# A change to a kernel

A Trainium2 kernel in raw Bass. Each change is traced through the code before it is run; then its result is given, and at the end why.

## The inputs

From the reference program:

~~~python
D_MODEL = 1024
BATCH = 1
SEQ = 1024
DEPTH = 1
DEC_BATCH = 8
DEC_SEQ = 8
PAST_LEN = 8192
PAGE_SIZE = 128
D_MIX = D_MODEL
RG_WIDTH = D_MIX // 2
RG_HEADS = 8
RG_HEAD_DIM = RG_WIDTH // RG_HEADS
CONV_WIDTH = 4
RG_C = 8.0
GLA_WIDTH = D_MIX - RG_WIDTH
GLA_HEADS = 4
GLA_DV = GLA_WIDTH // GLA_HEADS
GLA_DK = GLA_DV // 2
GLA_KEY_WIDTH = GLA_HEADS * GLA_DK
GLA_GATE_RANK = 16
GLA_GATE_NORMALIZER = 16.0
GLA_CHUNK = 32
D_FF = 2816
N_MEM = 256
XA_HEADS = 4
XA_HEAD_DIM = D_MODEL // XA_HEADS
EPS = 1e-6
OFF_RG_X = 0
OFF_RG_Y = OFF_RG_X + RG_WIDTH
OFF_Q = OFF_RG_Y + RG_WIDTH
OFF_K = OFF_Q + GLA_KEY_WIDTH
OFF_V = OFF_K + GLA_KEY_WIDTH
OFF_G = OFF_V + GLA_WIDTH
OFF_A = OFF_G + GLA_WIDTH
D_IN = OFF_A + GLA_GATE_RANK
kernel_name = "hymba_rglru_gla_macaron_memxattn_step"
~~~

The reference program's inputs, by name, type and shape:

~~~text
x_prompt: float32 [1, 1024, 1024]
x_sample: float32 [8, 8, 1024]
cache_mem_k: float32 [8, 256, 4, 256]
cache_mem_v: float32 [8, 256, 4, 256]
state_conv: float32 [8, 3, 512]
state_rglru: float32 [8, 512]
state_gla: float32 [8, 4, 64, 128]
mem_prompt: float32 [1, 256, 1024]
ffn1_norm: float32 [1024]
ffn1_w_gate: float32 [1024, 2816]
ffn1_w_up: float32 [1024, 2816]
ffn1_w_down: float32 [2816, 1024]
mix_norm: float32 [1024]
w_in: float32 [1024, 2576]
conv_w: float32 [4, 512]
conv_b: float32 [512]
rg_w_a: float32 [8, 64, 64]
rg_b_a: float32 [8, 64]
rg_w_x: float32 [8, 64, 64]
rg_b_x: float32 [8, 64]
rg_lambda: float32 [512]
rg_out_norm: float32 [512]
gla_w_a2: float32 [16, 256]
gla_b_a2: float32 [256]
gla_out_norm: float32 [128]
w_out: float32 [1024, 1024]
xattn_norm: float32 [1024]
mem_norm: float32 [1024]
w_cq: float32 [1024, 1024]
w_ck: float32 [1024, 1024]
w_cv: float32 [1024, 1024]
w_co: float32 [1024, 1024]
ffn2_norm: float32 [1024]
ffn2_w_gate: float32 [1024, 2816]
ffn2_w_up: float32 [1024, 2816]
ffn2_w_down: float32 [2816, 1024]
final_norm: float32 [1024]
~~~

## The kernel

This version passes the check below. Parts that the changes do not touch are left out, as marked.

~~~python
from contextlib import ExitStack
import concourse.bass as bass
from concourse import mybir
P = 128
D = 1024
KT = D // P
FF = 2816
FT = FF // P
SEQ, NSEQ, TS = 1024, 8, 8
SAMPLE = NSEQ * TS
TOK = SEQ + SAMPLE
MEM = 256
# ... lines 13 to 17 left out
NS = [384, 384, 320]
NMAX = 384
# ... lines 20 to 26 left out
GAINS = {"ffn1": 0, "mix": 8, "mem": 16, "xan": 24, "ffn2": 32, "fin": 40}
# ... lines 28 to 31 left out
NV = 88
# ... lines 33 to 51 left out
    return (s % 2, s // 2) if first else (s // 3, s % 3)
class Norm:
    def __init__(self, kind, n, groups, rows, N, outs):
        self.kind, self.n, self.groups, self.rows, self.N, self.outs = kind, n, groups, rows, N, outs
# ... lines 56 to 62 stand in the diff
        a = Norm(kind, n, 1, 4, NS[n], 1)
    elif kind == "glo":
        a = Norm(kind, n, 4, 1, NS[n], 1)
    elif kind == "mem":
        a = Norm(kind, n, 1, 8, MEM, 2)
    elif kind == "fin":
# ... lines 69 to 72 left out
    before = list(NORMS.values())
    a.quads = a.groups * a.rows // 4
    a.sq0 = sum(b.quads for b in before)
    a.sum0 = sum(b.quads for b in before if b.rows > 1)
    a.out0 = sum(b.outs for b in before)
    NORMS[kind, n] = a
for _k in [("ffn1", 0), ("ffn1", 1), ("ffn1", 2), ("mix", 0), ("mix", 1), ("rgo", 0), ("glo", 0), ("mix", 2), ("rgo", 1),
# ... lines 80 to 85 stand in the diff
def _turn(*key, full=True):
# ... lines 87 to 93 stand in the diff
        _next[ring] += 1
    TURN[key] = (b, _used[b], _filled[b])
    _used[b] += 1
    _filled[b] += full
def _spread_turns(kind, n):
    for g in range(NORMS[kind, n].groups):
# ... lines 100 to 114 left out
for _n in range(3):
    _norm_turns("ffn1", _n)
_norm_turns("mix", 0)
for _n in range(3):
# ... lines 119 to 151 left out
for _n in range(3):
# ... lines 153 to 190 left out
for _n in range(3):
    _norm_turns("fin", _n)
LAST_BANKS = [0, 2, 4, 5]
def program(nc, a, out):
# ... lines 195 to 197 left out
    with ctx:
# ... lines 199 to 206 left out
        sq, o = at("sq", [P, 4, NMAX], o)
        cst, o = at("cst", [P, NC_A], o)
        vec, o = at("vec", [P, NV], o)
        rgc, o = at("rgc", [P, 8, 4], o)
        st, o = at("st", [P, 2, 2, 12], o)
# ... lines 212 to 215 left out
        w_hi_sb, w_lo_sb, raw = w_sb[:, 0], w_sb[:, 1], w_raw[:, 1]
# ... lines 217 to 225 left out
        a_hi, a_lo = [None] * 3, [None] * 3
# ... lines 227 to 230 left out
        frow, _ = at("frow", [P, 4, TOK], o)
# ... lines 232 to 241 left out
        S, _ = at("S", [P, 8, 2, P], hole_hi)
# ... lines 243 to 268 left out
        B, _ = at("B", [P, 2, NMAX], o)
        I, _ = at("I", [P, 4, NMAX], o + 4 * 4 * NMAX)
# ... lines 271 to 273 left out
        E_, _ = at("E_", [P, 2, NMAX], q)
        T_, _ = at("T_", [P, 4, NMAX], o + 4 * 4 * NMAX)
# ... lines 276 to 311 left out
        ps = ctx.enter_context(nc.psum_tensor("ps", [P, 8, 512], F32))
# ... lines 313 to 315 left out
        def sem(name):
            return ctx.enter_context(nc.semaphore(name))
        raw_in = [sem(f"raw_in{k}") for k in range(6)]
        x_in = [sem(f"x_in{n}") for n in range(3)]
        const_in, mix_in, mem_in, state_in, s0_in = [sem(k) for k in ("const_in", "mix_in", "mem_in", "state_in", "s0_in")]
        kc_in = [sem(f"kc_in{k}") for k in range(6)]
        stored, states_stored, y_stored = sem("stored"), sem("states_stored"), sem("y_stored")
        w_hi, w_lo = sem("w_hi"), sem("w_lo")
        stage_in, stage_out = [sem(f"stage_in{k}") for k in range(3)], [sem(f"stage_out{k}") for k in range(3)]
        stage_hi, stage_lo = sem("stage_hi"), sem("stage_lo")
        gu_done, silu_done, h_done, hhi_done, hid_done = [sem(k) for k in ("gu_done", "silu_done", "h_done", "hhi_done", "hid_done")]
        down_done, x_added = sem("down_done"), sem("x_added")
# ... lines 328 to 333 stand in the diff
        scaled, normed = sem("scaled"), sem("normed")
        sel_done = sem("sel_done")
        bank_full = [sem(f"bank_full{b}") for b in range(8)]
        bank_free = [sem(f"bank_free{b}") for b in range(8)]
        dve_chain, act_chain = sem("dve_chain"), sem("act_chain")
        lam_done, pads_done = sem("lam_done"), sem("pads_done")
        taps_in, taps_out = sem("taps_in"), sem("taps_out")
        conv_done, mult_ready, rg_out = sem("conv_done"), sem("mult_ready"), sem("rg_out")
        decay_done, root_mult, y_done = sem("decay_done"), sem("root_mult"), sem("y_done")
        soft_done, eneg_done, edb_done, silug_done = [sem(k) for k in ("soft_done", "eneg_done", "edb_done", "silug_done")]
        b_out, db_out = sem("b_out"), sem("db_out")
        max_done, pr_done, ohi_done = sem("max_done"), sem("pr_done"), sem("ohi_done")
        maxs_done, ss_done, sv_done = sem("maxs_done"), sem("ss_done"), sem("sv_done")
        block = ctx.enter_context(nc.Block())
        def bank(*key):
            return ps[:, TURN[key][0], :]
        def fill_wait(eng, *key):
# ... lines 351 to 353 left out
        def full_wait(eng, *key):
            b, _, filled = TURN[key]
            eng.wait_ge(bank_full[b], filled + 1)
        def filled(ins, *key):
            ins.then_inc(bank_full[TURN[key][0]], 1)
        def release(ins, *key):
            ins.then_inc(bank_free[TURN[key][0]], 1)
        def read_wait(eng, *key):
            b, used, _ = TURN[key]
            eng.wait_ge(bank_free[b], used + 1)
        def tokens(n):
            return slice(OFFS[n], OFFS[n] + NS[n])
# ... lines 366 to 374 left out
        def wait_source(eng, kind, n):
            if kind == "ffn1":
                eng.wait_ge(x_in[n], 16)
# ... lines 378 to 381 left out
            elif kind == "glo":
                for t in range(TT):
                    for e in range(2):
                        read_wait(eng, "o", n, t, e)
# ... lines 386 to 397 left out
            v = bank("ot", 2, q)[:, b % 2 * MEM:(b % 2 + 1) * MEM].rearrange("p (c h t) -> p h c t", c=2, h=HEADS)
            return v[:, :, :, TS * (b % 4):TS * (b % 4) + TS]
        def squares(kind, n, q):
            if kind == "fin":
# ... lines 402 to 407 stand in the diff
        def pair_halves(kind, n, i):
            hi, lo = (xh[n], xl[n]) if kind == "mix" else (a_hi[n], a_lo[n])
            return hi[:, 2 * i:2 * i + 2, 0:NS[n]], lo[:, 2 * i:2 * i + 2, 0:NS[n]]
        def rows_apart(kind, n):
            return kind in ("ffn1", "fin") or kind == "ffn2" and n > 0
        @block.sync
        def _(sp):
            def load_x_half(h, done):
                sp.dma_start(x[:, 4 * h:4 * h + 4, tokens(0)], a["x"].rearrange("(k p) t -> p k t", p=P)[:, 4 * h:4 * h + 4, tokens(0)])\
                  .then_inc(done, 16)
# ... lines 418 to 424 stand in the diff
                sp.dma_start(raw[:, k, :], src[k][bass.ds(2 * it + half, 1), :, :].rearrange("a p n -> p (a n)")).then_inc(raw_in[k], 16)
            def stage_load(it, j):
                if not (isinstance(it, int) and it == 0 and j < 3):
# ... lines 428 to 434 left out
            def ffn_loads(f):
                G, X = f * GATE_UP_STEPS, f * DOWNS
                for k in range(6):
                    if f and k < RING:
                        sp.wait_ge(tile_done, MIX_TILES - RING + k + 1)
# ... lines 440 to 445 stand in the diff
                def body(it, first):
                    if f == 0:
                        for j in range(3):
                            stage_load(it, j)
                    sp.wait_ge(gu_done, G + 6 * it + (5 if first else 3))
# ... lines 451 to 457 left out
                    sp.wait_ge(gu_done, G + 6 * it + 6)
# ... lines 459 to 472 left out
            def cache_loads():
                for i in range(6, 2 * NSEQ):
                    b = (i - 6) % NSEQ
                    if b % 2:
                        full_wait(sp, "sc" if i - 6 < NSEQ else "pv", 2, 2, b // 2)
# ... lines 478 to 483 left out
            for t in range(MIX_TILES):
# ... lines 485 to 512 left out
                if t == FIRST["memk", 0] + 7:
                    for b in range(NSEQ):
                        read_wait(sp, "kvs", b)
                    read_wait(sp, "kv", 2, 1, 3)
# ... lines 517 to 528 left out
            def store_y(n, rows):
                sp.dma_start(out["y"].rearrange("(k p) t -> p k t", p=P)[:, rows, tokens(n)], yb[:, rows, tokens(n)]).then_inc(y_stored, 16)
            for n in range(3):
                sp.wait_ge(normed, NORMS["fin", n].out0 + 1)
# ... lines 533 to 536 left out
                read_wait(sp, "rb", "fin", n, 0)
# ... lines 538 to 540 left out
        def _(pool):
            def low(slot_, count):
                pool.wait_ge(w_hi, count)
                nc.gpsimd.tensor_tensor(w_lo_sb[:, slot_, :], raw[:, slot_, :], w_hi_sb[:, slot_, :].bitcast(F32), ALU.subtract)\
                  .then_inc(w_lo, 1)
            def stage_low(it, j):
                pool.wait_ge(stage_hi, STAGED * it + j + 1)
                nc.gpsimd.tensor_tensor(st_w[:, j % 3, 1, :], st_raw[:, j % 3, 1, :], st_w[:, j % 3, 0, :].bitcast(F32), ALU.subtract)\
                  .then_inc(stage_lo, 1)
# ... lines 550 to 555 stand in the diff
                    low(5, before + 6 * it + 6)
                    if f == 0:
                        for j in range(3):
                            stage_low(it, j)
# ... lines 560 to 567 left out
            def norm_sum(kind, n, q, done):
                p = NORMS[kind, n]
                buf = squares(kind, n, q)
                halves[0] += 1
                pool.wait_ge(squared, p.sq0 + q + 1)
                nc.gpsimd.tensor_tensor(buf[:, 0:2, 0:p.N], buf[:, 0:2, 0:p.N], buf[:, 2:4, 0:p.N], ALU.add).then_inc(pool_half, 1)
                pool.wait_ge(pool_half, halves[0])
                nc.gpsimd.tensor_tensor(buf[:, 0, 0:p.N], buf[:, 0, 0:p.N], buf[:, 1, 0:p.N], ALU.add).then_inc(done, 1)
# ... lines 576 to 602 left out
        def _(act):
            chain = [0]
            def link(ins):
                chain[0] += 1
                ins.then_inc(act_chain, 1)
                act.wait_ge(act_chain, chain[0])
# ... lines 609 to 612 left out
            def ffn_prep(f, it, k):
                before = f * (ITS + (mix_uses if k < RING else 0))
                prep(k, before + it + 1)
# ... lines 616 to 618 left out
            def norm_squares(kind, n, quads=(0, 1)):
                p = NORMS[kind, n]
                for q in quads[:p.quads]:
                    if q == 0:
                        wait_source(act, kind, n)
                    if q == 0:
                        before = [k for k, v in NORMS.items() if v.index == p.index - 1]
                        if before and not rows_apart(*before[0]):
                            act.wait_ge(normed, p.out0)
                    if kind == "ffn1" and n == 0 and q:
                        act.wait_ge(x_half_in, 16)
                    if kind == "fin":
                        if n:
                            act.wait_ge(sq_used, p.sq0 + q - 1)
                    elif kind == "mix" and n == 0 and q:
                        act.wait_ge(hid_done, GATE_UP_STEPS)
                    elif kind == "ffn1" and p.sq0 + q < 5:
                        if p.sq0 + q >= 2:
                            act.wait_ge(sq_used, p.sq0 + q - 1)
                    elif p.sq0 + q:
                        act.wait_ge(sq_used, p.sq0 + q)
                    nc.scalar.activation(squares(kind, n, q)[:, :, 0:p.N], norm_source(kind, n, q), ACT.Square).then_inc(squared, 1)
            def last_squares(lo, hi):
                act.wait_ge(x_added, 2 * DOWNS - KT + hi)
                nc.scalar.activation(last_sq[:, lo:hi, :], x[:, lo:hi, tokens(2)], ACT.Square).then_inc(last_squared, 1)
            def early_table(function, column):
                nc.scalar.activation(st[:, 0, 1, column:column + 1], vec[:, V_EPS:V_EPS + 1], function)
            def norm_root(kind, n):
# ... lines 647 to 649 left out
                else:
                    act.wait_ge(sq_used, p.sq0 + p.quads)
# ... lines 652 to 654 left out
                if kind == "glo":
                    ins = nc.scalar.activation(sq[:, 3, 0:p.N], bank("st", kind, n)[:, 0:p.N], ACT.Sqrt, bias=vec[:, V_EPS:V_EPS + 1],
                                               scale=1.0 / P)
                    release(ins, "st", kind, n)
                    return
                ins = nc.scalar.activation(st[:, p.index % 2, 0, 0:m], bank("st", kind, n)[:, 0:m], ACT.Sqrt, bias=vec[:, V_EPS:V_EPS + 1],
                                           scale=1.0 / (P * p.rows))
                release(ins, "st", kind, n)
            def norm(kind, n):
                norm_squares(kind, n)
                norm_root(kind, n)
            def pair_highs(kind, n):
                for i in range(4):
                    if i < 3:
                        act.wait_ge(rows_out, 3 * PAIRED.index((kind, n)) + i + 1)
# ... lines 670 to 680 stand in the diff
                    nc.scalar.activation(sil[:, s % 2, 0:N], ps[:, 4 + 2 * (s % 2), 0:N], ACT.Silu).then_inc(silu_done, 1)
                def body(it, first, last):
# ... lines 683 to 702 stand in the diff
                        pair_highs(kinds[0], 1)
                        step(q0, 1, first)
                        norm_squares(kinds[0], 2, (1,))
                        ffn_prep(f, it, 4)
                        step(q0, 2, first)
# ... lines 708 to 713 stand in the diff
                            ffn_prep(f, it, k)
                            step(q0, k - 3, first)
# ... lines 716 to 722 stand in the diff
                        norm_squares("fin", 1)
                        step(q0, 4, first)
                        norm_root("fin", 1)
                        early_table(ACT.Silu, 10)
                        step(q0, 5, first)
                        early_table(ACT.Sqrt, 11)
                        last_squares(0, 4)
                        last_squares(4, 6)
                        last_squares(6, 8)
                        norm_root("fin", 2)
                        return
                    if not (first or last):
                        ffn_prep(f, it + 1, 0)
                    step(q0, 4, first)
                    if not last:
                        if first:
                            ffn_prep(f, it + 1, 0)
                        ffn_prep(f, it + 1, 1)
                    step(q0, 5, first)
                    if not last:
                        ffn_prep(f, it + 1, 2)
                        ffn_prep(f, it + 1, 3)
# ... lines 745 to 747 left out
                    else:
                        norm("mix", 0)
                        pair_highs("mix", 0)
                body(0, True, False)
# ... lines 752 to 759 stand in the diff
            lam = vec[:, V_LAM:V_LAM + 4]
            link(nc.scalar.activation(rgc[:, 0, :], lam, ACT.Abs))
            nc.scalar.activation(rgc[:, 1, :], rgc[:, 0, :], ACT.Exp, scale=-1.0).then_inc(lam_done, 1)
            act.wait_ge(lam_done, 2)
            nc.scalar.activation(rgc[:, 3, :], rgc[:, 2, :], ACT.Ln).then_inc(lam_done, 1)
            def rg_gates(n):
                N = NS[n]
                for j in GATES:
                    full_wait(act, "gate", n, j)
# ... lines 769 to 777 left out
                for j in range(8):
                    read_wait(act, "gate", n, j)
# ... lines 780 to 922 left out
        def _(dve):
            chain = [0]
            def link(ins):
                chain[0] += 1
                ins.then_inc(dve_chain, 1)
                dve.wait_ge(dve_chain, chain[0])
            def norm_scale(kind, n):
                p = NORMS[kind, n]
                m = p.groups * p.T
                read_wait(dve, "st", kind, n)
                if p.index >= 2:
                    k2, n2 = list(NORMS)[p.index - 2]
                    full_wait(dve, "rb", k2, n2, NORMS[k2, n2].groups - 1)
                if kind == "glo":
                    nc.vector.reciprocal(sq[:, 3, 0:p.N], sq[:, 3, 0:p.N]).then_inc(scaled, 1)
                    return
                nc.vector.reciprocal(st[:, p.index % 2, 1, 0:m], st[:, p.index % 2, 0, 0:m]).then_inc(scaled, 1)
            def norm_sum(kind, n, q):
                p = NORMS[kind, n]
                dve.wait_ge(squared, p.sq0 + q + 1)
                buf = squares(kind, n, q)
                link(nc.vector.tensor_tensor(buf[:, 0:2, 0:p.N], buf[:, 0:2, 0:p.N], buf[:, 2:4, 0:p.N], ALU.add))
                nc.vector.tensor_tensor(buf[:, 0, 0:p.N], buf[:, 0, 0:p.N], buf[:, 1, 0:p.N], ALU.add).then_inc(summed, 1)
            def norm_head(kind, n, sums=(0, 1)):
                p = NORMS[kind, n]
                if p.rows > 1:
                    for q in sums[:p.quads]:
                        norm_sum(kind, n, q)
                norm_scale(kind, n)
            def norm_rows(kind, n, between=None):
# ... lines 953 to 956 left out
                for half in range(p.groups * p.rows // 4):
# ... lines 958 to 983 left out
                    if kind == "rgo":
                        hi, lo = mo_hi[:, 0:4, 0:N], mo_lo[:, 0:4, 0:N]
                    elif kind == "glo":
                        hi, lo = mo_hi[:, 4:8, 0:N], mo_lo[:, 4:8, 0:N]
                    elif kind in ("ffn1", "ffn2"):
                        hi, lo = a_hi[n][:, rows, :], a_lo[n][:, rows, :]
                    elif kind == "mix":
                        hi, lo = xh[n][:, rows, 0:N], xl[n][:, rows, 0:N]
                    elif kind == "mem":
                        hi, lo = xm_hi[:, rows, :], xm_lo[:, rows, :]
                    else:
                        hi, lo = xq_h[n][:, rows, 0:N], xq_l[n][:, rows, 0:N]
                    link(nc.vector.tensor_copy(hi, src))
                    nc.vector.tensor_tensor(lo, src, hi.bitcast(F32), ALU.subtract).then_inc(normed, 1)
                    dve.wait_ge(normed, p.out0 + half + 1)
                    if between and half == 0:
                        between()
            def pair_scale(kind, n, i):
                p = NORMS[kind, n]
                if i == 0:
                    full_wait(dve, "rb", kind, n, 0)
                if i >= 2:
                    dve.wait_ge(normed, p.out0 + i - 1)
                for r in range(2):
                    c = GAINS[kind] + 2 * i + r
                    ins = nc.vector.scalar_tensor_tensor(out=pair_rows(kind, n, i)[:, r, :], in0=x[:, 2 * i + r, tokens(n)],
                                                         scalar=vec[:, c:c + 1], in1=bank("rb", kind, n, 0)[:, 0:p.N],
                                                         op0=ALU.mult, op1=ALU.mult)
                if i < 3:
                    ins.then_inc(rows_out, 1)
                else:
                    release(ins, "rb", kind, n, 0)
            def pair_low(kind, n, i):
# ... lines 1017 to 1022 stand in the diff
                    if i:
                        pair_low(kind, n, i - 1)
                pair_low(kind, n, 3)
            def fin_rows(n, lo, hi):
                p = NORMS["fin", n]
                for row in range(lo, hi):
                    if row == 0:
                        full_wait(dve, "rb", "fin", n, 0)
# ... lines 1031 to 1033 left out
                    if row == 3:
                        ins.then_inc(normed, 1)
# ... lines 1036 to 1039 left out
            def norm_wait_free(kind, n):
                if kind == "mix" and n == 0:
                    dve.wait_ge(gu_done, GATE_UP_STEPS)
# ... lines 1043 to 1050 left out
            def norm(kind, n):
                norm_head(kind, n)
                norm_wait_free(kind, n)
                norm_rows(kind, n)
            def ffn(f):
                G, X, Q = f * GATE_UP_STEPS, f * DOWNS, 3 * KT
# ... lines 1057 to 1077 stand in the diff
                            dve.wait_ge(hid_done, G + q0 + s - 1)
                        nc.vector.tensor_tensor(hf[:, s % 2, 0:N], sil[:, s % 2, 0:N], ps[:, b + 1, 0:N], ALU.mult).then_inc(h_done, 1)
                        if f or not first:
                            dve.wait_ge(down_done, X + Q * it - Q + KT * (n + 1))
                        dve.wait_ge(h_done, G + q0 + s + 1)
                        nc.vector.tensor_copy(h_hi[ft][:, tokens(n)], hf[:, s % 2, 0:N]).then_inc(hhi_done, 1)
                        dve.wait_ge(hhi_done, G + q0 + s + 1)
# ... lines 1085 to 1088 left out
                    for n in range(3):
                        def add(m):
# ... lines 1091 to 1094 left out
                            nc.vector.scalar_tensor_tensor(out=x[:, m, tokens(n)], in0=ps[:, LAST_BANKS[m % 4] if last and f and n == 2 else m % 4, 0:NS[n]], scalar=0.5,
                                                           in1=x[:, m, tokens(n)], op0=ALU.mult, op1=ALU.add).then_inc(x_added, 1)
# ... lines 1097 to 1486 left out
        def _(pe):
# ... lines 1488 to 1491 left out
            def norm_stats(kind, n, quads=(0, 1)):
                p = NORMS[kind, n]
                dst = bank("st", kind, n)
                for q in quads[:p.quads]:
                    if q == 0:
                        fill_wait(pe, "st", kind, n)
                    if (kind, n) == ("fin", 0):
                        pe.wait_ge(pool_summed, q + 1)
                    elif kind == "fin":
                        pe.wait_ge(summed, NORMS["fin", 0].sum0 + q + 1)
                    elif p.rows > 1:
                        pe.wait_ge(summed, p.sum0 + q + 1)
                    else:
                        pe.wait_ge(squared, p.sq0 + q + 1)
                    if kind == "glo":
                        for g in range(HEADS):
                            ins = nc.tensor.matmul(dst[32 * g:32 * g + 32, 0:p.N], ones[:, 0:32], sq[:, g, 0:p.N], start=True, stop=True)
                        ins.then_inc(sq_used, 1)
                        continue
                    for g in range(p.groups):
                        for t in range(p.T):
                            c = min(t * P, p.N - P)
                            ins = nc.tensor.matmul(dst[:, g * p.T + t:g * p.T + t + 1], squares(kind, n, q)[:, g, c:c + P], ones[:, 0:1],
                                                   start=(q == 0 and g == 0 and t == 0), stop=(q == p.quads - 1), skip_group_check=True)
                    ins.then_inc(sq_used, 1)
# ... lines 1517 to 1527 left out
            def norm_spread(kind, n):
                p = NORMS[kind, n]
                pe.wait_ge(scaled, p.index + 1)
                if kind == "glo":
                    if n == 0:
                        pe.wait_ge(sel_done, 1)
                    for g in range(HEADS):
                        rows = slice(32 * g, 32 * g + 32)
                        fill_wait(pe, "rb", kind, n, g)
                        filled(nc.tensor.matmul(bank("rb", kind, n, g)[:, 0:p.N], sel[rows, 0:1].to_broadcast([32, P]),
                                                sq[rows, 3, 0:p.N], start=True, stop=True), "rb", kind, n, g)
                    return
                for g in range(p.groups):
                    fill_wait(pe, "rb", kind, n, g)
                    for t in range(p.T):
                        w = min(P, p.N - t * P)
                        col = g * p.T + t
                        ins = nc.tensor.matmul(bank("rb", kind, n, g)[:, t * P:t * P + w], st[:, p.index % 2, 1, col:col + 1].to_broadcast([P, P]),
                                               ident[:, P - w:P], start=True, stop=True)
                    filled(ins, "rb", kind, n, g)
            def norm(kind, n):
                norm_stats(kind, n)
                norm_spread(kind, n)
            def ffn(f):
                kinds = (("ffn1", "mix"), ("ffn2", "fin"))[f]
                T0 = f * FFN_TILES
                G, X, Q = f * GATE_UP_STEPS, f * DOWNS, 3 * KT
                def body(it, first, last=False):
# ... lines 1556 to 1567 stand in the diff
                        for u in range(2):
                            w = 2 * ft + u
# ... lines 1570 to 1576 stand in the diff
                                    norm_stats("fin", 0)
                                if f and last and (s, u, k) == (5, 0, 4):
                                    norm_spread("fin", 1)
                                c = slice(k * P, k * P + P)
                                ins = split_mm(ps[:, 4 + 2 * (s % 2) + u, 0:NS[n]], w_hi_sb[:, w, c], w_lo_sb[:, w, c],
# ... lines 1582 to 1588 stand in the diff
                            if f and last and (s, u) == (4, 0):
                                norm_spread("fin", 0)
                    def down(n, m, fts=(0, 1)):
                        b = LAST_BANKS[m % 4] if f and last and n == 2 else m % 4
                        if f and last and n == 2 and m < 4:
                            if 0 in fts and m < 2:
# ... lines 1595 to 1600 stand in the diff
                                           h_hi[ft][:, tokens(n)], h_lo[ft][:, tokens(n)], ft == 0, ft == 1)
                        if 1 in fts:
                            ins.then_inc(down_done, 1)
                    if f and last:
                        for s in range(4):
                            gate_up(s)
                        pe.wait_ge(w_lo, T0 + 6 * it + 6)
# ... lines 1608 to 1630 left out
                    pe.wait_ge(w_lo, T0 + 6 * it + 6)
                    for n in range(3):
                        pe.wait_ge(hid_done, G + 6 * it + (2 * n + 2 if first else 3 + n + 1))
                        for m in range(KT):
                            if last and n == 1 and m == 4:
                                pe.wait_ge(h_done, G + GATE_UP_STEPS)
                                norm_stats("mix", 0, (0,))
                            if last and n == 1 and m == 6:
                                norm_stats("mix", 0, (1,))
                            if last and n == 2 and m == 1:
# ... lines 1641 to 1646 stand in the diff
            def weights_wait(k4, group):
                pe.wait_ge(raw_in[k4], 16 * (ITS + group + 1))
            def tile(t, k4, group, hi, lo, N, norm_of=None, half_of=None, bank_after=None):
                weights_wait(k4, group)
# ... lines 1651 to 1656 left out
                for k in range(KT):
                    if norm_of in PAIRED and k % 2 == 0:
                        pe.wait_ge(normed, NORMS[norm_of].out0 + k // 2 + 1)
                    elif norm_of and norm_of not in PAIRED and k in (0, 4):
                        pe.wait_ge(normed, NORMS[norm_of].out0 + k // 4 + 1)
                    if half_of is not None and k == 4:
                        for i in range(TT):
                            read_wait(pe, "pv", half_of, i, 1)
# ... lines 1665 to 1705 left out
            def low_rank(n):
                N = NS[n]
                fill_wait(pe, "low", n)
                for kk in range(2):
                    for part in (xh[n], xl[n]):
                        first, last = kk == 0 and part is xh[n], kk == 1 and part is xl[n]
# ... lines 1712 to 1752 left out
            def gla_out(n, t):
# ... lines 1754 to 1756 left out
                for e in range(2):
                    fill_wait(pe, "o", n, t, e)
                    read_wait(pe, "at", n, t, e)
# ... lines 1760 to 1763 left out
                if prompt:
                    read_wait(pe, "kv", n, t, 2)
# ... lines 1766 to 1769 left out
                for p in range(2):
                    for at_, width, state in parts:
                        last = p == 1 and at_ + width == w
# ... lines 1773 to 1779 left out
            def gla_sample_kv(lo, hi):
                read_wait(pe, "kdt", 2, 2)
                for b in range(lo, hi):
                    rows = slice(32 * (b // 4), 32 * (b // 4) + 32)
                    fill_wait(pe, "kvs", b)
                    for p in range(2):
                        for e in range(2):
                            ins = nc.tensor.matmul(bank("kvs", b)[64 * e:64 * e + 64, p * P:(p + 1) * P],
# ... lines 1788 to 1794 stand in the diff
                t = FIRST[kind, n] + j
                tile(t, t % RING, t // RING, hi, lo, N, norm_of, half_of, t - 4 if kind == "gla" and j < 7 else None)
            def out_pair(n):
                N = NS[n]
                for half in range(2):
                    for j in range(2):
# ... lines 1801 to 1805 left out
                        elif j == 0:
                            pe.wait_ge(normed, NORMS["glo", n].out0 + 1)
# ... lines 1808 to 2033 left out
def kernel(**inputs):
# ... lines 2035 to 2050 left out
    vectors = np.concatenate([cols(i["ffn1_norm"]), cols(i["mix_norm"]), cols(i["mem_norm"]), cols(i["xattn_norm"]), cols(i["ffn2_norm"]),
# ... lines 2052 to 2107 left out
~~~

## The check

Each version is built for the chip and then run in the instruction-level simulator with its race detector on. The run must end, and the outputs must be finite and agree with the reference within bounds. A version can fail by a data race, a semaphore race, a deadlock, NaN or inf, wrong values, a read of memory that it has not written, or a refusal by the build. The simulator fills memory that was never written with NaN and refuses most reads of bytes that still belong to an earlier tile.

## Change 1, to the kernel above

~~~diff
--- before.py
+++ after.py
@@ -56,7 +56,7 @@
         self.T = (N + P - 1) // P
 GATES = [0, 4, 1, 5, 2, 6, 3, 7]
 NORMS = {}
-PAIRED = [("ffn1", 0), ("ffn1", 1), ("ffn1", 2), ("mix", 0), ("ffn2", 1), ("ffn2", 2)]
+PAIRED = [("ffn1", 1), ("ffn1", 2), ("ffn1", 0), ("mix", 0), ("ffn2", 1), ("ffn2", 2)]
 AFTER_XA = [("xan", 1), ("xan", 2), ("ffn2", 0)]
 def _norm(kind, n):
     if kind == "rgo":
@@ -80,6 +80,8 @@
            ("glo", 1), ("mem", 0), ("rgo", 2), ("glo", 2), ("xan", 0), ("xan", 1), ("xan", 2),
            ("ffn2", 0), ("ffn2", 1), ("ffn2", 2), ("fin", 0), ("fin", 1), ("fin", 2)]:
     _norm(*_k)
+for _n, _out in ((1, 0), (2, 4), (0, 8)):
+    NORMS["ffn1", _n].out0 = _out
 TURN = {}
 _used, _filled = [0] * 8, [0] * 8
 _next = {0: 0, 4: 0}
@@ -87,7 +89,10 @@
     ring = 0 if key[0] == "sc" or key[1] in ("ffn1", "ffn2") else 4
     if key[:3] in (("st", "ffn2", 0), ("rb", "ffn2", 0)):
         ring = 4
-    if key[1] == "fin":
+    if key == ("rb", "ffn1", 2, 0):
+        b = 2
+        _next[ring] += 1
+    elif key[1] == "fin":
         b = {0: 0, 1: 2, 2: 6}[key[2]] + (key[0] == "rb")
     else:
         b = ring + _next[ring] % 4
@@ -328,6 +333,8 @@
         tile_done, evicted = sem("tile_done"), sem("evicted")
         squared, summed, sq_used = sem("squared"), sem("summed"), sem("sq_used")
         x_half_in, sqrt_ready = sem("x_half_in"), sem("sqrt_ready")
+        gains_in, first_hi, first_lo = sem("gains_in"), sem("first_hi"), sem("first_lo")
+        raw_hi, raw_lo, raw_scaled = sem("raw_hi"), sem("raw_lo"), sem("raw_scaled")
         rows_out, hi_out = sem("rows_out"), sem("hi_out")
         pool_half, pool_summed, y_pair = sem("pool_half"), sem("pool_summed"), sem("y_pair")
         last_squared, last_summed, last_added, last_used = [sem(k) for k in ("last_squared", "last_summed", "last_added", "last_used")]
@@ -402,6 +409,8 @@
                 return fin_sq[:, q]
             return sq_b if q and ((kind, n) in (("ffn1", 0), ("ffn1", 1), ("mix", 0), ("ffn2", 1))) else sq
         def pair_rows(kind, n, i):
+            if (kind, n) == ("ffn1", 0):
+                return sq[:, 2 * i % 4:2 * i % 4 + 2, 0:NS[0]]
             if kind == "mix":
                 return sq[:, 2 * i % 4:2 * i % 4 + 2, 0:NS[n]]
             return frow[:, 2 * i % 4:2 * i % 4 + 2, TOK - NS[n]:TOK]
@@ -418,7 +427,6 @@
             def load_x(n):
                 sp.dma_start(x[:, :, tokens(n)], a["x"].rearrange("(k p) t -> p k t", p=P)[:, :, tokens(n)]).then_inc(x_in[n], 16)
             load_x_half(0, x_in[0])
-            load_x_half(1, x_half_in)
             def ffn_load(f, it, k):
                 src = [a[f"ffn{f + 1}_{w}"] for w in ("gate", "up", "gate", "up", "down", "down")]
                 half = (0, 0, 1, 1, 0, 1)[k]
@@ -440,6 +448,8 @@
                     elif f and k == RING:
                         sp.wait_ge(evicted, MIX_TILES)
                         sp.wait_ge(stored, 16 * 5)
+                    elif k == 1:
+                        load_x_half(1, x_half_in)
                     elif k in (2, 4):
                         load_x(k // 2)
                     ffn_load(f, 0, k)
@@ -550,6 +560,13 @@
             def ffn(f):
                 before = f * FFN_TILES
                 for k in range(4):
+                    if f == 0 and k == 0:
+                        for half in range(2):
+                            c = slice(512 * half, 512 * half + 512)
+                            pool.wait_ge(first_hi, half + 1)
+                            ins = nc.gpsimd.tensor_tensor(w_lo_sb[:, 0, c], raw[:, 0, c], w_hi_sb[:, 0, c].bitcast(F32), ALU.subtract)
+                            ins.then_inc(w_lo if half else first_lo, 1)
+                        continue
                     low(k, before + k + 1)
                 with pool.Fori(0, ITS - 1) as it:
                     low(4, before + 6 * it + 5)
@@ -670,11 +687,30 @@
                     else:
                         read_wait(act, "rb", kind, n, 0)
                     nc.scalar.activation(pair_halves(kind, n, i)[0], pair_rows(kind, n, i), ACT.Copy).then_inc(hi_out, 1)
+            def raw_highs(lo, hi):
+                if lo == 0:
+                    act.wait_ge(gains_in, 16)
+                    act.wait_ge(x_in[0], 16)
+                if lo == 4:
+                    act.wait_ge(x_half_in, 16)
+                for r in range(lo, hi):
+                    c = GAINS["ffn1"] + r
+                    nc.scalar.activation(a_hi[0][:, r, :], x[:, r, tokens(0)], ACT.Copy, scale=vec[:, c:c + 1]).then_inc(raw_hi, 1)
+            def first_weights(half):
+                if half == 0:
+                    act.wait_ge(raw_in[0], 16)
+                c = slice(512 * half, 512 * half + 512)
+                ins = nc.scalar.activation(w_hi_sb[:, 0, c], raw[:, 0, c], ACT.Copy).then_inc(first_hi, 1)
+                if half:
+                    act.wait_ge(first_hi, 2)
+                    nc.scalar.activation(st[:, 0, 1, 8:9], st[:, 0, 0, 0:1], ACT.Copy).then_inc(w_hi, 1)
             def ffn(f):
                 kinds = (("ffn1", "mix"), ("ffn2", "fin"))[f]
                 def step(q0, s, first):
                     _, n = ffn_step(first or isinstance(q0, int) and q0 == 6 * (ITS - 1) and f == 1, s)
                     act.wait_ge(gu_done, f * GATE_UP_STEPS + q0 + s + 1)
+                    if f == 0 and first and s < 2:
+                        act.wait_ge(raw_scaled, s + 1)
                     if f or not first or s >= 2:
                         act.wait_ge(h_done, f * GATE_UP_STEPS + q0 + s - 1)
                     N = NS[n]
@@ -683,20 +719,25 @@
                     q0 = 6 * it
                     if first:
                         if f == 0:
+                            raw_highs(0, 2)
+                            first_weights(0)
+                            raw_highs(2, 4)
+                            first_weights(1)
+                            raw_highs(4, 8)
+                            ffn_prep(0, 0, 1)
                             norm_squares("ffn1", 0)
-                            ffn_prep(0, 0, 0)
-                            ffn_prep(0, 0, 1)
+                            norm_squares("ffn1", 1, (0,))
+                            ffn_prep(0, 0, 2)
                             act.wait_ge(const_in, 32)
                             norm_root("ffn1", 0)
-                            norm_squares("ffn1", 1, (0,))
-                            pair_highs("ffn1", 0)
                             norm_squares("ffn1", 1, (1,))
+                            ffn_prep(0, 0, 3)
                         else:
                             ffn_prep(1, 0, 0)
                             ffn_prep(1, 0, 1)
                             norm_squares("ffn2", 1, (1,))
-                        ffn_prep(f, 0, 2)
-                        ffn_prep(f, 0, 3)
+                            ffn_prep(1, 0, 2)
+                            ffn_prep(1, 0, 3)
                         norm_root(kinds[0], 1)
                         step(q0, 0, first)
                         norm_squares(kinds[0], 2, (0,))
@@ -708,6 +749,9 @@
                         norm_root(kinds[0], 2)
                         ffn_prep(f, it, 5)
                         pair_highs(kinds[0], 2)
+                        if f == 0:
+                            step(q0, 3, first)
+                            pair_highs("ffn1", 0)
                     else:
                         step(q0, 0, first)
                         for k in (4, 5):
@@ -716,7 +760,8 @@
                     if f == 0 and not last:
                         for j in range(3):
                             stage_prep(it, j)
-                    step(q0, 3, first)
+                    if f or not first:
+                        step(q0, 3, first)
                     if f and last:
                         norm("fin", 0)
                         early_table(ACT.Silu, 9)
@@ -752,8 +797,9 @@
                 with act.Fori(1, ITS - 1) as it:
                     body(it, False, False)
                 body(ITS - 1, False, True)
+            act.dma_start(vec[:, 0:8], a["vectors"][:, 0:8]).then_inc(gains_in, 16)
             act.dma_start(cst[:, :], a["consts"][:, 0:NC_A]).then_inc(const_in, 16)
-            act.dma_start(vec[:, 0:NV], a["vectors"]).then_inc(const_in, 16)
+            act.dma_start(vec[:, 8:NV], a["vectors"][:, 8:NV]).then_inc(const_in, 16)
             act.wait_ge(sqrt_ready, 1)
             nc.scalar.activation(st[:, 1, 0, 0:1], st[:, 0, 0, 0:1], ACT.Sqrt)
             ffn(0)
@@ -1017,6 +1063,16 @@
                 hi, lo = pair_halves(kind, n, i)
                 dve.wait_ge(hi_out, 4 * PAIRED.index((kind, n)) + i + 1)
                 nc.vector.tensor_tensor(lo, pair_rows(kind, n, i), hi.bitcast(F32), ALU.subtract).then_inc(normed, 1)
+            def raw_lows():
+                dve.wait_ge(gains_in, 16)
+                dve.wait_ge(x_in[0], 16)
+                for r in range(KT):
+                    if r == 4:
+                        dve.wait_ge(x_half_in, 16)
+                    dve.wait_ge(raw_hi, r + 1)
+                    c = GAINS["ffn1"] + r
+                    nc.vector.scalar_tensor_tensor(out=a_lo[0][:, r, :], in0=x[:, r, tokens(0)], scalar=vec[:, c:c + 1],
+                                                   in1=a_hi[0][:, r, :].bitcast(F32), op0=ALU.mult, op1=ALU.subtract).then_inc(raw_lo, 1)
             def norm_pairs(kind, n):
                 for i in range(4):
                     pair_scale(kind, n, i)
@@ -1057,21 +1113,58 @@
                 kinds = (("ffn1", "mix"), ("ffn2", "fin"))[f]
                 def body(it, first, last=False):
                     q0 = 6 * it
+                    def scale_raw(s):
+                        rb = frow[:, 3, tokens(0)]
+                        if s == 0:
+                            full_wait(dve, "rb", "ffn1", 0, 0)
+                            link(nc.vector.tensor_copy(rb, bank("rb", "ffn1", 0, 0)[:, 0:NS[0]]))
+                        dve.wait_ge(gu_done, s + 1)
+                        b = 4 + 2 * s
+                        for u in range(2):
+                            ins = nc.vector.tensor_tensor(ps[:, b + u, 0:NS[0]], ps[:, b + u, 0:NS[0]], rb, ALU.mult)
+                        ins.then_inc(raw_scaled, 1)
+                    def renorm(lo, hi):
+                        for i in range(lo, hi):
+                            pair_scale("ffn1", 0, i)
+                            if i:
+                                pair_low("ffn1", 0, i - 1)
+                        if hi == 4:
+                            pair_low("ffn1", 0, 3)
                     def hidden(s):
                         ft, n = ffn_step(first or last and f == 1, s)
                         N = NS[n]
                         if first and s == 0:
                             if f == 0:
-                                norm_head("ffn1", 0)
-                                norm_pairs("ffn1", 0)
-                            norm_head(kinds[0], 1, (1,) if f else (0, 1))
+                                raw_lows()
+                                norm_sum("ffn1", 0, 0)
+                                norm_sum("ffn1", 0, 1)
+                                norm_sum("ffn1", 1, 0)
+                                norm_scale("ffn1", 0)
+                                norm_sum("ffn1", 1, 1)
+                                scale_raw(0)
+                                norm_scale("ffn1", 1)
+                                pair_scale("ffn1", 1, 0)
+                            else:
+                                norm_head(kinds[0], 1, (1,))
                         if first and s == 1:
-                            norm_pairs(kinds[0], 1)
+                            if f:
+                                norm_pairs(kinds[0], 1)
+                            else:
+                                for i in range(1, 4):
+                                    pair_scale("ffn1", 1, i)
+                                    pair_low("ffn1", 1, i - 1)
+                                pair_low("ffn1", 1, 3)
+                                scale_raw(1)
                             norm_sum(kinds[0], 2, 0)
                         if first and s == 2:
                             norm_head(kinds[0], 2, (1,))
                         if first and s == 3:
                             norm_pairs(kinds[0], 2)
+                        if first and f == 0 and s == 4:
+                            dve.wait_ge(sq_used, 6)
+                            renorm(0, 2)
+                        if first and f == 0 and s == 5:
+                            renorm(2, 4)
                         b = 4 + 2 * (s % 2)
                         dve.wait_ge(silu_done, G + q0 + s + 1)
                         if f or not first or s >= 2:
@@ -1556,12 +1649,11 @@
                     grouped = first or last and f == 1
                     def gate_up(s):
                         ft, n = ffn_step(grouped, s)
-                        if first and s == 0 and f == 0:
-                            norm("ffn1", 0)
-                        paired = first and ft == 0 and (kinds[0], n) in PAIRED
-                        if first and ft == 0 and not paired:
+                        unnormed = first and f == 0 and n == 0
+                        paired = first and ft == 0 and (kinds[0], n) in PAIRED and not unnormed
+                        if first and ft == 0 and not (paired or unnormed):
                             pe.wait_ge(normed, NORMS[kinds[0], n].out0 + 2)
-                        if n == 0:
+                        if n == 0 and not unnormed:
                             pe.wait_ge(w_lo, T0 + 6 * it + 2 * ft + 2)
                         if f or not first or s >= 2:
                             pe.wait_ge(h_done, G + 6 * it + s - 1)
@@ -1570,7 +1662,26 @@
                             for k in range(KT):
                                 if paired and u == 0 and k % 2 == 0:
                                     pe.wait_ge(normed, NORMS[kinds[0], n].out0 + k // 2 + 1)
-                                if first and s == 1 and u == 0 and k == 4:
+                                if unnormed and s == 0 and u == 0:
+                                    pe.wait_ge(raw_lo, k + 1)
+                                    if k in (0, 4):
+                                        pe.wait_ge(w_lo if k else first_lo, 1)
+                                elif unnormed and k == 0:
+                                    pe.wait_ge(w_lo, 2 * ft + u + 1)
+                                if unnormed and (s, u, k) == (0, 1, 0):
+                                    pe.wait_ge(const_in, 32)
+                                    norm_stats("ffn1", 0, (0,))
+                                if unnormed and (s, u, k) == (0, 1, 4):
+                                    norm_stats("ffn1", 0, (1,))
+                                if unnormed and (s, u, k) == (1, 0, 0):
+                                    norm_stats("ffn1", 1, (0,))
+                                if unnormed and (s, u, k) == (1, 0, 2):
+                                    norm_spread("ffn1", 0)
+                                if unnormed and (s, u, k) == (1, 0, 6):
+                                    norm_stats("ffn1", 1, (1,))
+                                if unnormed and (s, u, k) == (1, 1, 2):
+                                    norm_spread("ffn1", 1)
+                                if f and first and s == 1 and u == 0 and k == 4:
                                     norm_spread(kinds[0], 1)
                                 if f and last and (s, u, k) == (4, 0, 4):
                                     pe.wait_ge(x_added, X + Q * it + 2 * KT)
@@ -1582,7 +1693,7 @@
                                                a_hi[n][:, k, :], a_lo[n][:, k, :], k == 0, k == KT - 1)
                             if u:
                                 ins.then_inc(gu_done, 1)
-                            if first and s in (0, 2):
+                            if first and (s == 2 or s == 0 and f):
                                 norm_stats(kinds[0], n + 1, (u,))
                             if first and s == 3 and u == 0:
                                 norm_spread(kinds[0], 2)
@@ -1595,6 +1706,8 @@
                                 read_wait(pe, "st", "fin", m)
                         elif (f or not first or KT * n + m >= 4) and 0 in fts:
                             pe.wait_ge(x_added, X + Q * it + KT * n + m - 3)
+                        if first and f == 0 and (n, m) == (0, 1):
+                            read_wait(pe, "rb", "ffn1", 0, 0)
                         c = slice(m * P, m * P + P)
                         for ft in fts:
                             ins = split_mm(ps[:, b, 0:NS[n]], w_hi_sb[:, 4 + ft, c], w_lo_sb[:, 4 + ft, c],
@@ -1641,6 +1754,8 @@
                                 norm_spread("mix", 0)
                             down(n, m)
                 body(0, True)
+                if f == 0:
+                    pe.wait_ge(normed, NORMS["ffn1", 0].out0 + 4)
                 with pe.Fori(1, ITS - 1) as it:
                     body(it, False)
                 body(ITS - 1, False, True)
@@ -1788,7 +1903,6 @@
                                                    kdt[rows, b % 4, p * P + 64 * e:p * P + 64 * e + 64],
                                                    vt[rows, 2, (2 * p + e) * P:(2 * p + e + 1) * P], start=True, stop=True)
                     filled(ins, "kvs", b)
-            pe.wait_ge(const_in, 32)
             ffn(0)
             tiles(FIRST["rg", 0], 2, xn_hi, xn_lo, NS[0], ("mix", 0))
             def one(kind, n, j, hi, lo, N, norm_of=None, half_of=None):
~~~

### Trace

1. The diff, hunk by hunk.
 - `PAIRED` puts ("ffn1",0) third, and `out0` becomes 0, 4, 8 for n = 1, 2, 0. This moves the thresholds on `rows_out`, `hi_out` and `normed`.
 - `_turn` forces ("rb","ffn1",2,0) to bank 2.
 - New semaphores are `gains_in`, `first_hi`, `first_lo`, `raw_hi`, `raw_lo`, `raw_scaled`.
 - `pair_rows` for ("ffn1",0) becomes `sq`, two rows per pair.
 - Sync: the second x half loads before weight 1.
 - Pool: the low part of weight 0 is made in two halves.
 - ACT: `raw_highs`, `first_weights`, a `raw_scaled` wait in `step`, a new order of first-trip work, and step 3 followed by `pair_highs("ffn1", 0)`. The gain columns get their own DMA.
 - DVE: `raw_lows`, `scale_raw`, `renorm`, and a new `hidden`.
 - PE: the n = 0 gate/up runs on unnormalised x, with stats and spreads inside its matmuls. There is also a bank-1 wait before `down(0,1)`, a `normed` wait before the loop, and `const_in` moves inside.

2. Banks. The ring-0 turns give st 0 → bank 0, rb 0 → 1, st 1 → 2, rb 1 → 3, st 2 → 0, and rb 2 is forced to 2. Bank 1 stays held for the late renorm. Could `down(0,1)` overwrite it? `read_wait(pe, "rb", "ffn1", 0, 0)` stands before that matmul, and the release is on the fourth `pair_scale`. That closes it.

3. Loads and the first weight. `vec[:, 0:8]` raises `gains_in` to 16. The other two DMAs still sum to 32 on `const_in`, and 32 can only mean both are complete. In `ffn(0)`, PE reads `ones` and `ident` only in the norm calls, the first of which follows `pe.wait_ge(const_in, 32)`. For weight 0, Pool makes half 0 after `first_hi` 1 and half 1 after 2; the increments are `first_lo` 1, then `w_lo` 1. PE reads k = 0 after `first_lo` and k = 4 after `w_lo`, and it also waits on `raw_lo`, k + 1. `w_hi` gets its count from a dummy Copy after `first_hi` 2, so `prep(1)` makes it 2 as Pool's `low(1)` expects.

4. Operand legality. `scale_raw` multiplies one PSUM tensor by `frow[:, 3, tokens(0)]` in SBUF and writes fp32 PSUM. The Trainium skill allows VectorE at most one tensor input from PSUM, so this is legal. The frow columns are 0 to 383, while the pair rows for n = 1 use 704 to 1087 and for n = 2 use 768 to 1087, so they do not meet.

5. Can step 0 reach silu? ACT does raw highs, squares 0, then squares 1 quad 0 (needs `sq_used` 1), then root 0. PE supplies `sq_used` 1 at (0,1,0) after `summed` 1, and 2 at (0,1,4). DVE does sums 0,0, 0,1 and 1,0, then `norm_scale("ffn1", 0)`, which gives `scaled` 1. PE at (1,0,2) spreads into bank 1. `scale_raw(0)` needs that and `gu_done` 1, which PE passed at the end of s = 0. ACT `step(0)` then has `gu_done` 1 and `raw_scaled` 1. No cycle.

6. Is the PSUM rewrite ordered against ACT's read? `act.wait_ge(raw_scaled, s + 1)` stands before the Silu, and DVE reads bank b+1 after `silu_done`, which follows `raw_scaled`. For s = 1, `scale_raw(1)` waits `gu_done` 2. PE next writes banks 4 and 5 at s = 2, after `h_done` 1. Ordered.

7. hidden(1). DVE scales pairs 1 to 3 of n = 1 and calls `pair_low`. ACT runs `pair_highs(kinds[0], 1)` before `step(q0, 1, first)`. Index 0 gives `rows_out` 1, 2, 3, all raised by DVE before it waits on `silu_done` 2. Both sides advance.

8. hidden(2) and hidden(3). ACT makes step 2, then root 2. DVE's `norm_scale` for n = 2 waits for that root, and ACT's step 2 needs only `gu_done` 3 and `h_done` 1, so it gets there. In hidden(3) `norm_pairs` raises `rows_out` to 4, 5, 6 in one call while ACT is in `pair_highs(kinds[0], 2)`. ACT then runs step 3 (`gu_done` 4, `h_done` 2), so `silu_done` is 4 and hidden(3) finishes.

9. Buffer sq for the renorm. Squares of ("ffn1",2) use `sq` for both quads. `dve.wait_ge(sq_used, 6)` covers PE's last read of them. a_hi[0] is rewritten by ACT only after `step(q0, 1)`, which waited `gu_done` 2, the last n = 0 matmul. Both are closed.

10. The renorm handshake, with numbers. ("ffn1",0) has PAIRED index 2, so `act.wait_ge(rows_out, 3 * PAIRED.index((kind, n)) + i + 1)` asks 7, 8, 9 for i = 0, 1, 2; i = 3 waits for the bank-1 release. ACT calls all four in one `pair_highs("ffn1", 0)`, placed after step 3 and before `step(q0, 4, first)`.
 DVE splits the work: `renorm(0, 2)` in hidden(4), `renorm(2, 4)` in hidden(5). In hidden(4), pair_scale 0 makes `rows_out` 7, pair_scale 1 makes 8, and pair_low 0 waits `hi_out` 4·2 + 0 + 1 = 9, which ACT gives at i = 0.
 Then hidden(4) runs `dve.wait_ge(silu_done, G + q0 + s + 1)`, that is 5.

11. Who raises each? `silu_done` 5 comes from the Silu in `step(q0, 4, first)`. ACT is at i = 2 of `pair_highs`, waiting for `rows_out` 9. That is raised by `pair_scale("ffn1", 0, 2)` in `renorm(2, 4)`, under `s == 5`, behind the `silu_done` wait of hidden(4) on the same in-order queue. ACT's queue is in order too, so step 4 cannot pass `pair_highs`.
 Could another printed increment help? `rows_out` rises only in `pair_scale` for i < 3: three for n = 1, three for n = 2, two here, making 8. `silu_done` rises only in `step`, four times by then. Neither wait can be met.

12. Could hidden(5) be called before hidden(4)? The loop calling `hidden` is in left-out lines. The `h_done` and `hhi_done` counts G + q0 + s + 1 inside `hidden` require ascending s, so the reverse order would not work either.

13. Remaining places. PE goes through gate_up(4) after `h_done` 3, then stalls at gate_up(5), which needs `h_done` 4 (given by hidden(3)), or at the first down needing later hidden values. The added `normed` wait of 12 before the loop is never reached. These are consequences, not separate faults.

14. Weighing. The operands, first reads, banks and early ordering closed in the printed lines. The cycle between DVE in hidden(4) (`silu_done` 5) and ACT in `pair_highs("ffn1", 0)` (`rows_out` 9) depends on no timing and lies in the unrolled first trip, so it should be met on every schedule. The forecast is a deadlock.

Verdict before the run: it deadlocks (chance of passing: 4 in 100).

### Result

The version deadlocked.

~~~text
DeadlockException: Deadlock detected!
simulate(): machine quiescent with 46 timeline(s) still parked — deadlock:
  core 0 I-1018: parked on SemWait { wait: SyncWait { sync_type: semaphore, id: 153, ant_name: Some("rows_out"), wait_mode: sem_ge_imm, wait_value: Some(9), wait_reg: None }, receive_overhead_ns: 8 }
  core 0 I-147: parked on SemWait { wait: SyncWait { sync_type: semaphore, id: 132, ant_name: Some("stage_lo"), wait_mode: sem_ge_imm, wait_value: Some(1), wait_reg: None }, receive_overhead_ns: 0 }
  core 0 I-1977: parked on SemWait { wait: SyncWait { sync_type: semaphore, id: 134, ant_name: Some("silu_done"), wait_mode: sem_ge_imm, wait_value: Some(5), wait_reg: None }, receive_overhead_ns: 11 }
  core 0 I-4587: parked on SemWait { wait: SyncWait { sync_type: semaphore, id: 174, ant_name: Some("bank_free1"), wait_mode: sem_ge_imm, wait_value: Some(1), wait_reg: None }, receive_overhead_ns: 29 }
[cut]
~~~

## Trying a fix

Step 11 found it: I-1018 on `rows_out` 9 is ACT at i = 2 of `pair_highs("ffn1", 0)`, and I-1977 on `silu_done` 5 is DVE in hidden(4). `bank_free1` 1 is PE before `down(0, 1)`; `stage_lo` 1 is likely downstream. All four pairs must precede that Silu wait.

~~~diff
--- before.py
+++ after.py
@@ -1163,7 +1163,5 @@
                         if first and f == 0 and s == 4:
                             dve.wait_ge(sq_used, 6)
-                            renorm(0, 2)
-                        if first and f == 0 and s == 5:
-                            renorm(2, 4)
+                            renorm(0, 4)
                         b = 4 + 2 * (s % 2)
                         dve.wait_ge(silu_done, G + q0 + s + 1)
~~~

In hidden(4) DVE now raises `rows_out` 7, 8, 9 and frees bank 1, while ACT answers with `hi_out` 9 to 12; ACT then reaches step 4 and `silu_done` 5. The totals stay 9, 12 and `normed` 12, and `sq` is still guarded by `sq_used` 6 and the pair waits. The left-out calls of `hidden` and any race later in the run, which the deadlock hid, remain the risk; it looks moderate. Chance of passing: 80 in 100.

The patched version passed the check.

The run confirms that the cycle was the fault; the patched version was not run on a chip. The patch cures it: DVE's order now fits ACT's single `pair_highs` call. "All four pairs must precede that Silu wait" holds only while that call stays whole and ahead of `step(q0, 4, first)`, and then only for the four `pair_scale` calls and the first two `pair_low` calls: ACT waits for nothing that the last two `pair_low` calls give. By the printed waits, splitting it around `step(q0, 4, first)` should serve too, and would keep the division of `renorm` over hidden(4) and hidden(5), which is given up.

## Why change 1 failed

The deciding rule comes from the code: each engine issues its waits in program order, and each of the two waits needs an increment issued behind the other. The Trainium skill's tensor-engine page calls the ACT and DVE queues strict FIFO, so a chip would hang too (not run).

Before the change, `norm_pairs("ffn1", 0)` ran whole in hidden(0), ahead of its Silu wait, and ACT's whole `pair_highs("ffn1", 0)` stood before `step(q0, 0, first)`.

The trace in hindsight. The forecast was right, and for the real cause. Steps 10 and 11 decided it.

Step 13 is false: PE "stalls at gate_up(5), which needs `h_done` 4 (given by hidden(3)), or at the first down needing later hidden values". hidden(3) finishes, so `h_done` 4 is met. The downs of n = 0 need `hid_done` 2, from the first two hidden steps. PE's stop is likely the `bank_free1` wait in `down(0, 1)`.

Step 5 rested partly on left-out lines of `norm_root`, step 2 on the left-out body of `_norm_turns`, and the "only in the norm calls" of step 3 on left-out PE lines. Step 14 therefore says too much with "closed in the printed lines". Step 12 said openly that the loop calling `hidden` is left out; the parked `silu_done` 5 settles that hidden(4) was reached first. The pass of the patched version shows that no second fault stood behind the deadlock in this check.

To carry over. When a producer's loop is split across steps on one engine while its consumer stays a single loop on another, check for each iteration that the consumer does not wait for an increment the producer issues only after a result the consumer's engine has queued behind that wait.
